# A change to a kernel

A Trainium2 kernel in Tile for eight cores. Each change is traced through the code before it is run; then its result is given, and at the end why.

## The inputs

From the reference program:

~~~python
D_MODEL = 1024
BATCH = 1
SEQ = 512
DEPTH = 2
N_MIXERS = 2
N_SSD = (DEPTH + 1) // 2
N_GMLP = DEPTH // 2
SSD_EXPAND = 2
SSD_INNER = SSD_EXPAND * D_MODEL
SSD_HEADDIM = 64
SSD_HEADS = SSD_INNER // SSD_HEADDIM
SSD_GROUPS = 8
SSD_STATE = 128
SSD_CONV_DIM = SSD_INNER + 2 * SSD_GROUPS * SSD_STATE
SSD_IN_DIM = 2 * SSD_INNER + 2 * SSD_GROUPS * SSD_STATE + SSD_HEADS
CONV_K = 4
CHUNK = 128
DT_MIN = 0.001
DT_MAX = 0.1
GMLP_INNER = 2 * D_MODEL
GMLP_GROUPS = 16
GMLP_GROUP_DIM = GMLP_INNER // GMLP_GROUPS
GMLP_CHUNK = 128
FFN_DIM = int(math.ceil((8 * D_MODEL / 3) / 256) * 256)
PLE_DIM = 256
RMS_EPS = 1e-6
LN_EPS = 1e-5
kernel_name = 'hybrid_ssd_gmlp_trunk'
_first_inputs = setup_float32
_narrow_inputs = setup_float32
~~~

The reference program's inputs, by name, type and shape, before any split over the cores:

~~~text
x: bfloat16 [1, 512, 1024]
p: bfloat16 [2, 1, 512, 256]
norm_mix: bfloat16 [2, 1024]
norm_ffn: bfloat16 [2, 1024]
ssd_w_in: bfloat16 [1, 1024, 6176]
ssd_conv_w: bfloat16 [1, 4, 4096]
ssd_conv_b: bfloat16 [1, 4096]
ssd_dt_bias: bfloat16 [1, 32]
ssd_a_log: bfloat16 [1, 32]
ssd_d: bfloat16 [1, 32]
ssd_norm_w: bfloat16 [1, 2048]
ssd_w_out: bfloat16 [1, 2048, 1024]
gmlp_w_in: bfloat16 [1, 1024, 4096]
gmlp_b_in: bfloat16 [1, 4096]
gmlp_ln_w: bfloat16 [1, 2048]
gmlp_ln_b: bfloat16 [1, 2048]
gmlp_w_s: bfloat16 [1, 16, 128, 128]
gmlp_b_s: bfloat16 [1, 16, 128]
gmlp_w_out: bfloat16 [1, 2048, 1024]
ffn_w_gate: bfloat16 [2, 1024, 2816]
ffn_w_up: bfloat16 [2, 1024, 2816]
ffn_w_down: bfloat16 [2, 2816, 1024]
ple_w_proj: bfloat16 [2, 256, 1024]
ple_norm: bfloat16 [2, 1024]
ple_gate_norm: bfloat16 [2, 1024]
ple_w_gate: bfloat16 [2, 1024, 1024]
final_norm: bfloat16 [1024]
~~~

## The kernel

This version passes the check below. Parts that the changes do not touch are left out, as marked.

~~~python
from concourse import mybir
import concourse.bass as bass
BF = mybir.dt.bfloat16
HF = mybir.dt.float16
F32 = mybir.dt.float32
ALU = mybir.AluOpType
ACT = mybir.ActivationFunctionType
AX = mybir.AxisListType
# ... lines 9 to 23 stand in the diff
            return 1200.0
        return 2400.0 if self.cols.get(k - 2, 0) < 3060 else 1950.0
    def span(self, ap):
        dims = ap.ap
        width = dims[0][0] or 1
        lo = ap.offset % width if isinstance(ap.offset, int) else 0
        return lo, lo + sum((n - 1) * st for st, n in dims[1:]) + 1
    def ready(self, ap):
        lo, hi = self.span(ap)
        w = self.writes.get(ap.name, {})
# ... lines 34 to 43 stand in the diff
                n *= 4
            dur = max(n / self.pe_rate(t), 0.026)
            k = int((t + 8.6) / 3.4133)
            self.cols[k] = self.cols.get(k, 0) + n
# ... lines 48 to 94 stand in the diff
    def __getattr__(self, op):
        f = getattr(self.real, op)
        def call(*a, **k):
            r = f(*a, **k)
            self.last = r
            if op in ("dma_start", "partition_id", "preload_act_table", "preload_act_table_set", "memset", "affine_select"):
                return r
            aps = [x for x in list(a) + [v for n, v in k.items() if n not in ("out", "accum_out")] if hasattr(x, "free_size")]
# ... lines 103 to 112 stand in the diff
    return {
        "ssd_dt_bias": (None, W8),
        "ssd_a_log": (None, W8),
# ... lines 116 to 127 left out
def kernel(tc, ins, outs):
    nc = tc.nc
    E = Steps()
    V, S, P, T = (Engine(E, r, e) for r, e in ((nc.vector, "DVE"), (nc.scalar, "ACT"), (nc.gpsimd, "POOL"), (nc.tensor, "PE")))
    out = outs[0]
    def dep(later, earlier):
# ... lines 134 to 139 left out
    with (
        tc.sbuf_pool(name="const", bufs=1) as cp,
        tc.sbuf_pool(name="common", bufs=3) as common,
        tc.psum_pool(name="ps", bufs=1) as ps,
    ):
        pools = [cp]
        late_cm = []
        tmp_cm = tc.sbuf_pool(name="tmp0", bufs=2)
        tmp0 = tmp_cm.__enter__()
        class wk:
            @staticmethod
            def tile(shape, dt, name):
                return (tmp0 if name in SSD_TILES else common if name in ROW_TILES else late_cm[1]).tile(shape, dt, name=name, bufs=BUFS.get(name, 2))
        early_cm = tc.sbuf_pool(name="early", bufs=1)
        ep = early_cm.__enter__()
        def ct(shape, dt=BF, name=None):
            return pools[-1].tile(shape, dt, name=name)
# ... lines 157 to 163 stand in the diff
        onesf = ct([128, 128], name="onesf")
        V.memset(onesf[:], 1.0)
        warm = ct([128, 256], name="warm")
        V.memset(warm[:], 0.0)
        ident = ct([128, 128], name="ident")
        P.affine_select(out=ident[:], in_=onesf[:], pattern=[[-1, 128]], compare_op=ALU.is_equal, fill=0.0, base=0, channel_multiplier=1)
        def D(out, in_):
# ... lines 171 to 173 left out
            E.move(out, None, n, 335e3 if run >= 512 else 180e3, 0.9, E.free["PE"] if E.live else 0.0)
# ... lines 175 to 180 left out
        S.dma_start(out=vr0[:], in_=r2(ins["norm_mix"][0:1, :]))
        S.dma_start(out=hv[:, 1, :], in_=ins["ssd_a_log"][0:1, :].to_broadcast((128, 4)))
        S.dma_start(out=hv[:, 0, :], in_=ins["ssd_dt_bias"][0:1, :].to_broadcast((128, 4)))
        S.preload_act_table_set("natural_log_exp_and_others")
# ... lines 185 to 203 left out
        D(out=hv[:, 2, :], in_=ins["ssd_d"][0:1, :].to_broadcast((128, 4)))
        wz = et([128, 8, 256], name="wz")
        D(out=wz[:], in_=w_in[:, bass.ds(pid * 256, 256)].rearrange("(k p) c -> p k c", p=128))
        wo = et([128, 2, 1024], name="wo")
        D(out=wo[:], in_=ins["ssd_w_out"][0].rearrange("(m p) c -> p m c", p=128))
# ... lines 209 to 221 left out
        P.affine_select(out=tri[:], in_=onesf[:], pattern=[[1, 128]], compare_op=ALU.is_ge, fill=0.0, base=0, channel_multiplier=-1)
        stri = ct([128, 128], name="stri")
        P.affine_select(out=stri[:], in_=onesf[:], pattern=[[-1, 128]], compare_op=ALU.is_gt, fill=0.0, base=0, channel_multiplier=1)
# ... lines 225 to 239 left out
        def load_ple(l):
            pp = ct([128, 2, 1024], name=f"wpp{l}")
# ... lines 242 to 257 left out
        a2a_d, ag_d, st_d, fin_d = {}, {}, {}, {}
# ... lines 259 to 271 left out
        with tc.collective(replica_groups=G, shared_outs=shared, sems=11 * NP) as cc:
            sems = list(cc.sems)
            def send(dst, src, **kw):
                sem = sems.pop(0)
                n = dst.partition_size() * dst.free_size() * (4 if str(dst.dtype).endswith("32") else 2)
                E.move(dst, src, n, 360e3, 0.45)
                inc = cc.remote_dma_broadcast_einops(dst, src, remote_sem=sem, **kw)
                cc.wait_inc(sem, inc, acquire=[dst])
# ... lines 280 to 282 left out
            def start_fillers():
                pw = pt([128, 256], F32, "t", "pt")
                def filler():
# ... lines 286 to 289 left out
            identh = ct([128, 128], HF, name="identh")
# ... lines 291 to 296 left out
            vec = ct([128, 68], F32, name="vec")
# ... lines 298 to 313 left out
            def x_stats(q):
                for j in (2 * q, 2 * q + 1):
                    sqx = wk.tile([128, 1024], BF, name="sqx")
# ... lines 317 to 331 left out
            def x_rsb(q):
                pb = pt([128, 256], F32, "s", "pss")
# ... lines 334 to 337 left out
            dD = et([128, 2, 128], HF, name="dD")
# ... lines 339 to 356 left out
            sm = ct([128, 4, 12], F32, name="sm")
# ... lines 358 to 372 left out
            def decay_da(v, na):
                V.scalar_tensor_tensor(dt[:], v[:], 0.0, na[:], ALU.max, ALU.add)
                V.tensor_tensor(dab[:], dt[:], bc4(aneg[:]), ALU.mult)
                pm = pt([128, 4, 12], F32, "s", "pss")
# ... lines 377 to 380 left out
            def decay_rh(j):
                rh = wk.tile([128, 4, 128], BF, name="rh")
                V.tensor_tensor(
                    rh[:],
                    tri[:].unsqueeze(1).to_broadcast((128, 4, 128)),
                    dab[:, j, :].unsqueeze(2).to_broadcast((128, 4, 128)),
                    ALU.mult,
                )
                return rh
            def decay_lm(j, rh):
                pl = pt([128, 512], F32, "s", "pss")
                T.matmul(pl[:], stri[:], rh[:], start=True, stop=True)
                S.activation(Lm[:, j, :], pl[:], ACT.Exp)
            def aneg_exp():
                S.activation(aneg[:], hv[:, 1, :], ACT.Exp)
            def aneg_neg():
                V.tensor_scalar(aneg[:], aneg[:], -1.0, None, ALU.mult)
            h = ct([128, 8, 64], F32, name="h")
            pT = ct([128, 4, 64], name="pT")
            def own_rows():
                px = pt([128, 8, 64], BF, "t", "pt")
                for o in range(8):
                    for j in range(4):
                        T.transpose(px[:, o, 16 * j : 16 * j + 16], xo[:, j, 128 * o : 128 * o + 128], ident[0:16, 0:16])
                V.tensor_copy(h[:], px[:])
                px = pt([128, 4, 64], BF, "t", "pt")
                for l in range(2):
                    for k in range(2):
                        for j in range(4):
                            T.transpose(px[:, 2 * l + k, 16 * j : 16 * j + 16], po[:, l, j, 128 * k : 128 * k + 128], ident[0:16, 0:16])
                V.tensor_copy(pT[:], px[:])
            xbc = et([128, 4, 512], HF, name="xbc")
            sz = et([128, 4, 256], F32, name="sz")
            yT = et([128, 2, 512], HF, name="yT")
            st = et([128, 4, 256], name="st")
            def in_xbc(q, c):
                t0, N = 256 * q, 256
                w = (wx[:, :, 0:128], wx[:, :, 128:256], wb[:], wc[:])[c]
                pp = pt([128, N])
                for k in range(8):
                    T.matmul(pp[:], w[:, k, :], hnT[:, k, t0 : t0 + N], start=k == 0, stop=k == 7)
                return pp
            def pre_evac(q, c, pp):
                V.tensor_tensor(pre[:, c, 3 + 256 * q : 259 + 256 * q], pp[:], rsb[:, 256 * q : 256 * q + 256], ALU.mult)
            def conv(q, c):
                t0, N = 256 * q, 256
                pp = pt([128, N])
                for t in range(4):
                    T.matmul(pp[:], dg[:, c, t, :], pre[:, c, t0 + t : t0 + t + N], start=t == 0, stop=t == 3)
                S.activation(xbc[:, c, t0 : t0 + N], pp[:], ACT.Silu, bias=vec1[:, 16 + c : 17 + c])
            def in_z(j):
                pp = pt([128, 256])
# ... lines 433 to 442 stand in the diff
                for c in range(3):
# ... lines 444 to 535 stand in the diff
                return sq
            def spread(rs, nt):
# ... lines 538 to 659 stand in the diff
                vv = wk.tile([128, 2, 256], F32, name="vv")
                bst = wk.tile([128, 2, 6], F32, name="bst")
                uu = wk.tile([128, 2, 256], BF, name="uu")
                def gather(jj):
# ... lines 664 to 698 stand in the diff
                agg = wk.tile([128, 2, 8, 6], F32, name="agg")
                V.tensor_copy(agg[:], st_d[q][:].rearrange("p r (j s) -> p j r s", s=6))
# ... lines 701 to 748 stand in the diff
            def front():
                x_stats(0)
                aneg_exp()
# ... lines 752 to 763 left out
                p0.append(in_xbc(0, 1))
# ... lines 765 to 767 left out
                p0.append(in_xbc(0, 2))
# ... lines 769 to 771 left out
                p0.append(in_xbc(0, 3))
# ... lines 773 to 779 left out
                S.preload_act_table(ACT.Silu)
                p1.append(in_xbc(1, 1))
                pre_evac(1, 0, p1[0])
                p1.append(in_xbc(1, 2))
                pre_evac(1, 1, p1[1])
# ... lines 785 to 824 stand in the diff
                yield from gmlp(q)
                yield from reduce_rows(2, q)
                yield from norm_send(2, q, nffn[1])
                yield from ffn(1, 2, 3, q)
                yield from reduce_rows(3, q)
                yield from ple(1, q)
                yield from final_rows(q)
            def switch():
                early_cm.__exit__(None, None, None)
                tmp_cm.__exit__(None, None, None)
                late_cm.append(tc.sbuf_pool(name="late", bufs=1, reuse_waits="tile"))
# ... lines 836 to 844 stand in the diff
                u = ct([128, 8, 352], name="wu1")
                d = ct([128, 3, 1024], name="wd1")
                pp = ct([128, 2, 1024], name="wpp1")
                pg = ct([128, 8, 1024], name="wpg1")
                gw.extend((wgi, wgo))
                wg.append(g), wu.append(u), wd.append(d), wpp.append(pp), wpg.append(pg)
                kp = lambda a: a.rearrange("(k p) c -> p k c", p=128)
                gin = ins["gmlp_w_in"][0]
                jobs = [
                    (wgi[:, :, 256:512], kp(gin[:, bass.ds(pid * 256 + 2048, 256)])),
                    (wgi[:, :, 0:256], kp(gin[:, bass.ds(pid * 256, 256)])),
                    (wgo[:], kp(ins["gmlp_w_out"][0])),
                    (pp[:], kp(ins["ple_w_proj"][1])),
                ]
                for t, n in ((g, "ffn_w_gate"), (u, "ffn_w_up")):
                    for i in range(2):
                        jobs.append((t[:, 4 * i : 4 * i + 4, :], kp(ins[n][1])[:, 4 * i : 4 * i + 4, :]))
                jobs.append((d[:, 0:2, :], kp(ins["ffn_w_down"][1][0:256, :])))
                jobs.append((d[0:96, 2, :], ins["ffn_w_down"][1][256:352, :]))
                for i in range(4):
                    jobs.append((pg[:, 2 * i : 2 * i + 2, :], kp(ins["ple_w_gate"][1])[:, 2 * i : 2 * i + 2, :]))
# ... lines 866 to 889 stand in the diff
            with tc.manual_schedule(engines={getattr(mybir.EngineType, e) for e in ("PE", "DVE", "Activation", "Pool", "SP")}):
                E.run()
            late_cm[0].__exit__(None, None, None)
~~~

## The check

Each version is built for the chip and then run in the instruction-level simulator with its race detector on. The run must end, and the outputs must be finite and agree with the reference within bounds. A version can fail by a data race, a semaphore race, a deadlock, NaN or inf, wrong values, a read of memory that it has not written, or a refusal by the build. The simulator fills memory that was never written with NaN and refuses most reads of bytes that still belong to an earlier tile. Tile gives a tile its slot at its first write; tiles of one tag take their slots in the order in which the code first writes them, while other ready work may be reordered; a deadlock over slots is found when the kernel is built.

## Change 1, to the kernel above

~~~diff
--- before.py
+++ after.py
@@ -9,15 +9,16 @@
 G = [list(range(8))]
 W8 = ("core_a", "core_b", "hbm")
 NP = 2
-BUFS = {"esq": 1, "ew": 1, "ot": 1, "rws": 1, "sqx": 1, "rwf": 1, "sg": 3, "g": 4, "gss": 4}
+BUFS = {"esq": 1, "ew": 1, "ot": 1, "rws": 1, "sqx": 1, "rwf": 1, "sg": 3, "g": 4, "gss": 4, "xd": 4, "wm": 4, "bt": 4, "xe": 3, "gs": 1, "cbm": 4, "gn": 4}
 ROW_TILES = ("esq", "ew", "rws", "rwf", "a2s", "nsq", "nhw", "nrs", "hns")
 SSD_TILES = ("sqx", "rh", "dtv", "dtn", "cbm", "wm", "xd", "xe", "bt", "sd", "g", "y1", "gs", "gss", "gn")
-HOP = 0.12
+HOP = {"PE": 0.2, "DVE": 0.13, "ACT": 0.13, "POOL": 0.13}
 class Steps:
     def __init__(self):
         self.free = {"PE": 0.3, "DVE": 0.3, "ACT": 0.3, "POOL": 1.3, "DMA": 1.2}
         self.writes, self.live, self.done = {}, [], {}
-        self.end, self.cols, self.filler = 0.0, {}, None
+        self.end, self.cols, self.filler, self.cur = 0.0, {}, None, None
+        self.slots, self.held = {"a": [0.0] * 4, "t": [0.0] * 2, "s": [0.0] * 2}, {}
     def pe_rate(self, t):
         k = int((t + 8.6) / 3.4133)
         if self.cols.get(k - 1, 0) < 3060:
@@ -34,10 +35,9 @@
         if (lo, hi) in w:
             return w[lo, hi]
         return max((t for (a, b), t in w.items() if a < hi and b > lo), default=0.0)
-    def note(self, eng, op, outs, ins, dur=None, after=0.0):
+    def note(self, eng, op, outs, ins):
         n = outs[0].free_size()
-        dep = max([self.ready(a) for a in ins] + [0.0])
-        t = max(self.free[eng], dep + HOP if dep else 0.0, after)
+        t = max([self.free[eng]] + [self.ready(a) for a in ins])
         if eng == "PE":
             n = ins[-1].free_size() if op == "matmul" else n
             if str(ins[0].dtype).endswith("32"):
@@ -48,47 +48,68 @@
         elif eng == "DVE":
             dur = 0.07 + n * (0.00105 if op in ("tensor_tensor", "scalar_tensor_tensor", "tensor_copy") else 0.0008)
         elif eng == "ACT":
-            dur = 0.17 + n * 0.0007
-        elif eng == "POOL":
+            dur = 0.15 + n * 0.0007 + (0.1 if len(outs) > 1 else 0)
+        else:
             dur = 0.51 + 0.15 * (n - 1) if outs[0].ap[0][1] <= 128 and n <= 2 else 0.14 + n * 0.0017
         self.free[eng] = t + dur
-        self.end = max(self.end, t + dur)
+        done = t + dur + HOP[eng]
+        self.end = max(self.end, done)
         for o in outs:
-            self.writes.setdefault(o.name, {})[self.span(o)] = t + dur
+            self.writes.setdefault(o.name, {})[self.span(o)] = done
+        if eng != "PE":
+            for a in ins:
+                tag = self.held.pop(a.name, None)
+                if tag:
+                    self.slots[tag].append(done)
+    def alloc(self, tag, name):
+        if self.slots[tag]:
+            self.slots[tag].remove(min(self.slots[tag]))
+        self.held[name] = tag
     def move(self, dst, src, nbytes, rate, lat, after=0.0):
         t = max(self.free["DMA"], after)
         if src is not None:
-            t = max(t, self.ready(src) + 0.45)
+            t = max(t, self.ready(src) + 0.35)
+            self.free["POOL"] = max(self.free["POOL"], self.ready(src)) + 0.1
         self.free["DMA"] = t + nbytes / rate
         self.end = max(self.end, self.free["DMA"] + lat)
         self.writes.setdefault(dst.name, {})[self.span(dst)] = self.free["DMA"] + lat
-    def add(self, gen, prio):
-        self.live.append([gen, prio, self.free["PE"], None])
-    def fire(self, name, lat=0.0):
-        self.done[name] = self.end + HOP
+    def add(self, gen, prio, eng="PE", ready=0.0):
+        self.live.append([gen, prio, ready, eng, None])
+    def spawn(self, gen, eng, prio=-1):
+        self.add(gen, prio, eng, self.end)
+    def fire(self, name, at=None):
+        self.done[name] = self.end if at is None else at
+    def start(self, th):
+        t = max(th[2], self.free[th[3] if th[3] in self.free else "PE"])
+        if th[3] not in self.free:
+            for tag in th[3][2:]:
+                t = max(t, min(self.slots[tag], default=1e9))
+        return t
     def run(self):
         while self.live:
             for th in self.live:
-                if th[3] is not None and th[3] in self.done:
-                    th[2], th[3] = max(th[2], self.done[th[3]]), None
-            free = [th for th in self.live if th[3] is None]
-            now = max(self.free["PE"], min(th[2] for th in free))
-            th = min((th for th in free if th[2] <= now), key=lambda th: (th[1], th[2]))
-            if self.filler is not None and th[2] < 1e6:
-                while self.free["PE"] < th[2] - 0.35:
+                if th[4] is not None and th[4] in self.done:
+                    th[2], th[4] = max(th[2], self.done[th[4]]), None
+            cands = sorted(((self.start(th), th[1], i) for i, th in enumerate(self.live) if th[4] is None))
+            s, _, i = cands[0]
+            eng = self.live[i][3][:2]
+            same = [(p, t, i) for t, p, i in cands if t <= s + 0.02 and self.live[i][3][:2] == eng]
+            th = self.live[min(same)[2]]
+            if eng == "PE" and self.filler is not None:
+                while self.free["PE"] < s - 0.35:
                     self.filler()
-            self.end = th[2]
+            self.end, self.cur = s, th
             try:
                 r = next(th[0])
             except StopIteration:
                 self.live.remove(th)
                 continue
             if isinstance(r, str):
-                th[3] = r
-                continue
-            th[2] = self.end + HOP if r[1] else now
-            if len(r) > 2:
-                th[1] = r[2]
+                th[2], th[3] = self.end, r
+            elif isinstance(r[1], str):
+                th[2], th[3], th[4] = self.end, r[0], r[1]
+            else:
+                th[2], th[3] = s + r[1], r[0]
 class Engine:
     def __init__(self, steps, real, eng):
         self.steps, self.real, self.eng, self.last = steps, real, eng, None
@@ -103,10 +124,7 @@
             outs = [k[n] for n in ("out", "accum_out") if n in k]
             if "out" not in k:
                 outs, aps = [aps[0]] + outs, aps[1:]
-            if op == "bn_aggr" or op == "bn_stats":
-                self.steps.note(self.eng, op, outs, aps, after=self.steps.free[self.eng])
-            else:
-                self.steps.note(self.eng, op, outs, aps)
+            self.steps.note(self.eng, op, outs, aps)
             return r
         return call
 def input_shard_spec():
@@ -157,7 +175,9 @@
         def et(shape, dt=BF, name=None):
             return ep.tile(shape, dt, name=name)
         def pt(shape, dt=F32, tag="a", name="pa"):
-            return ps.tile(shape, dt, tag=tag, name=name, bufs={"a": 4, "t": 2, "s": 2}[tag])
+            t = ps.tile(shape, dt, tag=tag, name=name, bufs={"a": 4, "t": 2, "s": 2}[tag])
+            E.alloc(tag, t[:].name)
+            return t
         xr = et([128, 4, 1024], name="xr")
         xin = ins["x"][0].rearrange("(j p) d -> p j d", p=128)
         r2 = lambda a: a.rearrange("l (k c) -> (l k) c", c=128)
@@ -433,10 +453,29 @@
                 for k in range(8):
                     T.matmul(pp[:], hnT[:, k, 128 * j : 128 * j + 128], wz[:, k, :], start=k == 0, stop=k == 7)
                 S.activation(sz[:, j, :], pp[:], ACT.Silu, scale=rsx[:, j : j + 1])
+                E.fire(f"z{j}")
             hb = lambda a: a.unsqueeze(2).to_broadcast((128, 4, 64))
             h4 = lambda a: a.rearrange("p (h c) -> p h c", c=64)
             sds = {}
+            xes, bts = {}, {}
+            def state_chain():
+                for j in range(3):
+                    yield ("PEa", f"xe{j}")
+                    pst = pt([128, 256])
+                    T.matmul(pst[:], bts[j][:], xes[j][:], start=True, stop=True)
+                    if j == 0:
+                        yield "ACT"
+                        S.copy(st[:, 1, :], pst[:])
+                    else:
+                        yield "DVE"
+                        V.tensor_tensor(st[:, j + 1, :], sd[:], pst[:], ALU.add)
+                    E.fire(f"st{j + 1}")
+                    if j < 2:
+                        yield "POOL"
+                        sd = wk.tile([128, 256], F32, name="sd")
+                        P.tensor_tensor(h4(sd[:]), h4(st[:, j + 1, :]), hb(sm[:, j + 1, 8:12]), ALU.mult)
             def ssd_chunk(j):
+                yield ("PEts", f"conv{j // 2}")
                 cs = slice(128 * j, 128 * j + 128)
                 B, C = xbc[:, 2, cs], xbc[:, 3, cs]
                 ptk = pt([128, 384], HF, "t", "pt")
@@ -444,92 +483,96 @@
                     T.transpose(ptk[:, 128 * c : 128 * c + 128], xbc[:, c, cs], identh[:])
                 pcb = pt([128, 128], F32, "s", "pss")
                 T.matmul(pcb[:], B, C, start=True, stop=True)
+                yield "ACT"
+                bts[j] = bt = wk.tile([128, 128], BF, name="bt")
+                S.copy(bt[:], ptk[:, 256:384])
+                yield ("DVE", 0)
                 xd = wk.tile([128, 256], BF, name="xd")
                 V.tensor_tensor(h4(xd[:]), h4(ptk[:, 0:256]), hb(dt[:, j, :]), ALU.mult)
-                bt = wk.tile([128, 128], BF, name="bt")
-                S.copy(bt[:], ptk[:, 256:384])
                 cbm = wk.tile([128, 128], BF, name="cbm")
                 V.tensor_tensor(cbm[:], pcb[:], tri[:], ALU.mult)
+                yield ("POOL", 0.45)
+                if j < 3:
+                    xes[j] = xe = wk.tile([128, 256], BF, name="xe")
+                    P.tensor_tensor(h4(xe[:]), h4(xd[:]), hb(sm[:, j, 4:8]), ALU.mult)
+                    E.fire(f"xe{j}")
+                yield ("DVE", 0.2)
                 wm = wk.tile([128, 4, 128], BF, name="wm")
                 V.tensor_tensor(wm[:], Lm[:, j, :].rearrange("p (h l) -> p h l", l=128), cbm[:].unsqueeze(1).to_broadcast((128, 4, 128)), ALU.mult)
-                yield 0.3, 0.6
-                xe = wk.tile([128, 256], BF, name="xe")
-                P.tensor_tensor(h4(xe[:]), h4(xd[:]), hb(sm[:, j, 4:8]), ALU.mult)
-                yield 0, 0.8
+                yield ("PEa", f"st{j}") if j else "PEa"
+                py = pt([128, 2, 256])
+                for m in range(2):
+                    T.matmul(py[:, 0, 128 * m : 128 * m + 128], xbc[:, m, cs], dD[:, m, :], start=True, stop=False, skip_group_check=True)
+                    for hh in (2 * m, 2 * m + 1):
+                        T.matmul(py[:, 0, 64 * hh : 64 * hh + 64], wm[:, hh, :], xd[:, 64 * hh : 64 * hh + 64], start=False, stop=True, skip_group_check=True)
                 if j > 0:
-                    yield f"st{j}"
-                if j < 3:
-                    pst = pt([128, 256])
-                    T.matmul(pst[:], bt[:], xe[:], start=True, stop=True)
-                py = pt([128, 256])
-                for m in range(2):
-                    T.matmul(py[:, 128 * m : 128 * m + 128], xbc[:, m, cs], dD[:, m, :], start=True, stop=False, skip_group_check=True)
-                    for hh in (2 * m, 2 * m + 1):
-                        T.matmul(py[:, 64 * hh : 64 * hh + 64], wm[:, hh, :], xd[:, 64 * hh : 64 * hh + 64], start=False, stop=True, skip_group_check=True)
-                if j > 0:
-                    pyo = pt([128, 256])
-                    T.matmul(pyo[:], C, st[:, j, :], start=True, stop=True)
-                if j == 0:
-                    S.copy(st[:, 1, :], pst[:])
-                elif j < 3:
-                    V.tensor_tensor(st[:, j + 1, :], sds[j][:], pst[:], ALU.add)
+                    T.matmul(py[:, 1, :], C, st[:, j, :], start=True, stop=True, skip_group_check=True)
+                yield ("DVE", f"z{j}")
                 g = wk.tile([128, 256], F32, name="g")
                 if j > 0:
                     y1 = wk.tile([128, 256], F32, name="y1")
-                    V.tensor_tensor(h4(y1[:]), h4(pyo[:]), hb(sm[:, j, 0:4]), ALU.mult)
-                    V.tensor_tensor(y1[:], y1[:], py[:], ALU.add)
+                    V.tensor_tensor(h4(y1[:]), h4(py[:, 1, :]), hb(sm[:, j, 0:4]), ALU.mult)
+                    V.tensor_tensor(y1[:], y1[:], py[:, 0, :], ALU.add)
                     V.tensor_tensor(g[:], y1[:], sz[:, j, :], ALU.mult)
                 else:
-                    V.tensor_tensor(g[:], py[:], sz[:, j, :], ALU.mult)
-                yield 0.6, 0.6
-                if j < 2:
-                    sds[j + 1] = wk.tile([128, 256], F32, name="sd")
-                    P.tensor_tensor(h4(sds[j + 1][:]), h4(st[:, j + 1, :]), hb(sm[:, j + 1, 8:12]), ALU.mult)
-                E.fire(f"st{j + 1}", 0.3)
-                yield 0, 0.6
+                    V.tensor_tensor(g[:], py[:, 0, :], sz[:, j, :], ALU.mult)
+                yield "ACT"
                 gs = wk.tile([128, 256], BF, name="gs")
                 ss = wk.tile([128, 1], F32, name="gss")
                 S.activation(gs[:], g[:], ACT.Square, accum_out=ss[:])
-                yield 0, 0.7
+                yield "DVE"
                 V.tensor_scalar(ss[:], ss[:], 1.0 / 256, 1e-5, ALU.mult, ALU.add)
-                yield 0, 0.25
+                yield "POOL"
                 rsqrt(ss[:], ss[:])
-                yield 0, 0.7
+                yield "DVE"
                 gn = wk.tile([128, 256], HF, name="gn")
                 V.tensor_scalar(gn[:], g[:], ss[:], None, ALU.mult)
-                yield 0, 0.35
+                yield "PEt"
                 pg = pt([128, 2, 128], HF, "t", "pt")
                 for m in range(2):
                     T.transpose(pg[:, m, :], gn[:, 128 * m : 128 * m + 128], identh[:])
+                yield "ACT"
                 S.activation(yT[:, 0, cs], pg[:, 0, :], ACT.Copy, scale=vec1[:, 20:21])
+                yield ("DVE", 0)
                 V.tensor_scalar(yT[:, 1, cs], pg[:, 1, :], vec1[:, 21:22], None, ALU.mult)
-                yield 0.13, 0.6
-            def partial_send(s, q, rows, movs):
+                E.fire(f"y{j}")
+            def partial_send(s, q, rows, movs, prio):
                 src = wk.tile([128, 8, 8, 32], HF if s == 0 else BF, "a2s")
-                for o2 in range(4):
-                    pp = pt([128, 2, 256])
-                    for oo in range(2):
-                        o = 2 * o2 + oo
-                        for i, (w, mv) in enumerate(zip(rows, movs)):
-                            T.matmul(pp[:, oo, :], w[:, 128 * o : 128 * o + 128], mv, start=i == 0, stop=i == len(movs) - 1)
+                left = [4]
+                def evac(o2, pp):
                     dst = src[:, :, 2 * o2 : 2 * o2 + 2, :].rearrange("p s o t -> p o s t")
                     sv = pp[:].rearrange("p o (s t) -> p o s t", t=32)
                     if o2 % 2:
                         S.copy(dst, sv)
                     else:
                         V.tensor_copy(dst, sv)
-                    yield 0.265 * len(movs), 0.7 if o2 == 3 else 0
+                    left[0] -= 1
+                    if not left[0]:
+                        E.fire(f"a2s{s}{q}")
+                    return
+                    yield
+                for o2 in range(4):
+                    if o2:
+                        yield ("PEa", 0)
+                    pp = pt([128, 2, 256])
+                    for oo in range(2):
+                        o = 2 * o2 + oo
+                        for i, (w, mv) in enumerate(zip(rows, movs)):
+                            T.matmul(pp[:, oo, :], w[:, 128 * o : 128 * o + 128], mv, start=i == 0, stop=i == len(movs) - 1)
+                    E.spawn(evac(o2, pp), "ACT" if o2 % 2 else "DVE")
+                yield ("POOL", f"a2s{s}{q}")
                 send(a2a_d[s, q][:], src[:].rearrange("p s o t -> p s (o t)"), rearrange="R p S f -> S p R f")
-                yield 0, 3.0, q / 10
+                E.cur[1] = prio
             def rows_of(q):
                 return h[:, :, 32 * q : 32 * q + 32]
             def reduce_rows(s, q):
+                yield "PEa"
                 pp = pt([128, 8, 32])
                 for r in range(8):
                     T.matmul(pp[:].rearrange("p o t -> p (o t)"), ident[:], a2a_d[s, q][:, r, :], start=r == 0, stop=r == 7)
+                yield "DVE"
                 hr = rows_of(q)
                 V.tensor_tensor(hr, hr, pp[:], ALU.add)
-                yield 1.05, 0.6
             def square_rows(q):
                 sq = wk.tile([128, 8, 32], BF, name="nsq")
                 S.activation(sq[:], rows_of(q), ACT.Square)
@@ -538,122 +581,140 @@
                 pb = pt([128, nt], F32, "s", "pss")
                 T.matmul(pb[:], rs[:].to_broadcast((nt, 128)), identf[0:nt, 0:nt], start=True, stop=True)
                 return pb
-            def norm_rs(q, nt=32, sq=None, up=1.0):
-                if sq is None:
-                    sq = square_rows(q)
-                    yield 0, 0.5
+            def norm_rs(nt, sq, up=1.0):
+                yield "PEs"
                 pn = pt([nt, 1], F32, "s", "pss")
                 for o in range(8):
                     T.matmul(pn[:], sq[:, o, :], onesf[:, 0:1], start=o == 0, stop=o == 7)
+                yield "DVE"
                 rs = wk.tile([nt, 1], F32, name="nrs")
                 V.tensor_scalar(rs[:], pn[:], 1.0 / 1024 / up**2, 1e-6 / up**2, ALU.mult, ALU.add)
-                yield 0.2, 0.4
+                yield "POOL"
                 rsqrt(rs[:], rs[:])
-                yield 0, 0.7
                 return rs
             def norm_send(s, q, w):
+                yield "POOL"
                 hr = rows_of(q)
                 hw = wk.tile([128, 8, 32], F32, name="nhw")
                 P.tensor_tensor(hw[:], hr, w.unsqueeze(2).to_broadcast((128, 8, 32)), ALU.mult)
-                rs = yield from norm_rs(q)
+                yield ("ACT", 0)
+                sq = square_rows(q)
+                rs = yield from norm_rs(32, sq)
+                yield "PEs"
                 pb = spread(rs, 32)
+                yield "DVE"
                 hn = wk.tile([128, 8, 32], HF, name="hns")
                 V.tensor_tensor(hn[:], hw[:], pb[:].unsqueeze(1).to_broadcast((128, 8, 32)), ALU.mult)
-                yield 0.1, 0.5
+                yield "POOL"
                 send(ag_d[s, q][:].rearrange("p r o t -> p r (o t)"), hn[:].rearrange("p o t -> p (o t)"), repeat="R p f -> S p R f")
-                yield 0, 2.7, 2 + s + q / 10
+                E.cur[1] = 2 + s + q / 10
             def ffn(l, s_in, s_out, q):
                 d = ag_d[s_in, q]
                 mid = wk.tile([128, 3, 256], BF, name="mid")
+                def gate(t, M, pgu):
+                    sg = wk.tile([128, 256], F32, name="sg")
+                    S.activation(sg[:M, :], pgu[:M, 0, :], ACT.Silu)
+                    yield ("DVE", f"up{l}{q}{t}")
+                    V.tensor_tensor(mid[:M, t, :], sg[:M, :], pgu[:M, 1, :], ALU.mult)
+                    E.fire(f"mid{l}{q}{t}")
                 for t in range(3):
                     M = 128 if t < 2 else 96
+                    yield "PEa" if t == 0 else ("PEa", 0)
                     pgu = pt([128, 2, 256])
                     for i, w in enumerate((wg[l], wu[l])):
+                        if i:
+                            yield ("PE", 0)
                         for k in range(8):
                             T.matmul(pgu[:M, i, :], w[:, k, 128 * t : 128 * t + M], d[:, :, k, :], start=k == 0, stop=k == 7)
                         if i == 0:
-                            yield 1.05, 0
-                    sg = wk.tile([128, 256], F32, name="sg")
-                    S.activation(sg[:M, :], pgu[:M, 0, :], ACT.Silu)
-                    V.tensor_tensor(mid[:M, t, :], sg[:M, :], pgu[:M, 1, :], ALU.mult)
-                    yield 1.05, t == 2
+                            E.spawn(gate(t, M, pgu), "ACT")
+                        else:
+                            E.fire(f"up{l}{q}{t}")
                 rows = [wd[l][:, 0, :], wd[l][:, 1, :], wd[l][0:96, 2, :]]
                 movs = [mid[:, 0, :], mid[:, 1, :], mid[0:96, 2, :]]
-                yield from partial_send(s_out, q, rows, movs)
+                yield ("PEa", f"mid{l}{q}2")
+                yield from partial_send(s_out, q, rows, movs, q / 10)
             eh = ct([128, 2, 8, 64], F32, name="eh")
             def ple_embed(l):
                 pe = pt([128, 8, 64])
                 for o in range(8):
                     for k in range(2):
                         T.matmul(pe[:, o, :], wpp[l][:, k, 128 * o : 128 * o + 128], pT[:, 2 * l + k, :], start=k == 0, stop=k == 1)
+                yield "ACT"
                 sq = wk.tile([128, 8, 64], BF, name="esq")
                 S.activation(sq[:], pe[:], ACT.Square)
+                yield ("DVE", 0.6)
                 ew = wk.tile([128, 8, 64], F32, name="ew")
                 V.scalar_tensor_tensor(ew[:], pe[:], 0.5, nple[l].unsqueeze(2).to_broadcast((128, 8, 64)), ALU.mult, ALU.mult)
-                yield 0.55, 1.0
-                rs = yield from norm_rs(0, 64, sq)
+                rs = yield from norm_rs(64, sq)
+                yield "PEs"
                 pb = spread(rs, 64)
+                yield "DVE"
                 V.tensor_tensor(eh[:, l, :, :], ew[:], pb[:].unsqueeze(1).to_broadcast((128, 8, 64)), ALU.mult)
-                yield 0.1, 0
+                E.fire(f"embed{l}")
             def ple(l, q):
                 hr = rows_of(q)
                 e = eh[:, l, :, 32 * q : 32 * q + 32]
+                yield ("DVE", f"embed{l}")
                 hg = wk.tile([128, 8, 32], HF, name="hg")
                 V.scalar_tensor_tensor(hg[:], hr, 1.0 / 16, nplg[l].unsqueeze(2).to_broadcast((128, 8, 32)), ALU.mult, ALU.mult)
-                sq = square_rows(q)
-                yield 0, 0.45
+                base = wk.tile([128, 8, 32], F32, name="pbase")
+                rb = wk.tile([128, 32], F32, name="prb")
+                def side():
+                    sq = square_rows(q)
+                    rs = yield from norm_rs(32, sq)
+                    yield "PEs"
+                    pb = spread(rs, 32)
+                    yield "DVE"
+                    V.tensor_copy(rb[:], pb[:])
+                    E.fire(f"rb{l}{q}")
+                    yield "POOL"
+                    P.tensor_tensor(base[:], hr, e, ALU.add)
+                    E.fire(f"base{l}{q}")
+                E.add(side(), q / 10 - 0.05, "ACT", E.cur[2])
+                yield "PEa"
                 pp = pt([128, 8, 32])
                 for o in range(8):
                     for k in range(8):
                         T.matmul(pp[:, o, :], wpg[l][:, k, 128 * o : 128 * o + 128], hg[:, k, :], start=k == 0, stop=k == 7)
-                    if o == 0:
-                        pn = norm_rs(q, 32, sq)
-                        next(pn)
                     if o == 3:
-                        next(pn)
-                        base = wk.tile([128, 8, 32], F32, name="pbase")
-                        P.tensor_tensor(base[:], hr, e, ALU.add)
-                try:
-                    next(pn)
-                except StopIteration as r:
-                    rs = r.value
-                yield 1.8, 0
-                pb = spread(rs, 32)
-                rb = wk.tile([128, 32], F32, name="prb")
-                V.tensor_copy(rb[:], pb[:])
+                        yield ("PE", 0)
+                yield ("DVE", f"rb{l}{q}")
                 th = wk.tile([128, 8, 32], F32, name="pth")
                 V.tensor_tensor(th[:], pp[:], rb[:].unsqueeze(1).to_broadcast((128, 8, 32)), ALU.mult)
-                yield 0, 0.6
+                yield "ACT"
                 S.activation(th[:], th[:], ACT.Tanh, scale=8.0)
-                yield 0, 0.4
+                yield ("DVE", f"base{l}{q}")
                 V.tensor_tensor(th[:], th[:], e, ALU.mult)
                 V.tensor_tensor(hr, base[:], th[:], ALU.add)
-                yield 0, 0.5
             wsT = ct([128, 2, 128], name="wsT")
             Cg = ct([128, 2, 128], F32, name="Cg")
             def gmlp_setup():
+                yield "PEt"
                 pw = pt([128, 2, 128], BF, "t", "pt")
                 for g in range(2):
                     T.transpose(pw[:, g, :], wsn[:, g, :], ident[:])
+                yield "DVE"
                 V.tensor_tensor(wsT[:], pw[:], tri[:].unsqueeze(1).to_broadcast((128, 2, 128)), ALU.mult)
-                yield 0.15, 0.8
+                yield "PEs"
                 prs = pt([128, 2, 128], F32, "s", "pss")
                 for g in range(2):
                     T.matmul(prs[0:1, g, :], onesf[:, 0:1], wsT[:, g, :], start=True, stop=True)
+                yield "DVE"
                 rws = wk.tile([1, 2, 2, 128], BF, name="rws")
                 rwf = wk.tile([1, 2, 128], F32, name="rwf")
                 V.tensor_copy(rwf[:], prs[0:1, :, :])
                 V.tensor_copy(rws[:, 0, :, :], rwf[:])
                 V.tensor_tensor(rws[:, 1, :, :], rwf[:], rws[:, 0, :, :], ALU.subtract)
-                yield 0.15, 1.2
+                yield "PEs"
                 pc = pt([128, 2, 128], F32, "s", "pss")
                 for g in range(2):
                     gs = slice(128 * g, 128 * g + 128)
                     T.matmul(pc[:, g, :], lnbr[:, gs], rws[:, 0, g, :], start=True, stop=False)
                     T.matmul(pc[:, g, :], lnbr[:, gs], rws[:, 1, g, :], start=False, stop=False)
                     T.matmul(pc[:, g, :], onesf[0:1, :], bsr[:, g, :], start=False, stop=True)
+                yield "DVE"
                 V.tensor_copy(Cg[:], pc[:])
-                yield 0.4, 0
             def gmlp(q):
                 d = ag_d[1, q]
                 wgi, wgo = gw
@@ -664,35 +725,49 @@
                     dc = wk.tile([128, 8, 128], HF, name="dc")
                     V.tensor_copy(dc[:].rearrange("p k (r i) -> p k r i", i=16), d[:, :, :, 16 * jj : 16 * jj + 16].rearrange("p r k i -> p k r i"))
                     return dc
+                left = [2]
+                def v_tail(jj, pp):
+                    S.activation(vv[:, jj, :], pp[:], ACT.Gelu)
+                    yield "DVE"
+                    V.bn_stats(bst[:, jj, :], vv[:, jj, :])
+                    left[0] -= 1
+                    if not left[0]:
+                        yield "POOL"
+                        send(st_d[q][:], bst[:].rearrange("p j s -> p (j s)"), repeat="R p f -> S p R f")
+                        E.fire(f"stats{q}")
                 def v_part(jj, dc):
                     pp = pt([128, 256])
                     for k in range(8):
                         T.matmul(pp[:], dc[:, k, :], wgi[:, k, 256:512], start=k == 0, stop=False)
                     T.matmul(pp[:], onesf[0:1, :], bvv[:], start=False, stop=True)
-                    S.activation(vv[:, jj, :], pp[:], ACT.Gelu)
-                    V.bn_stats(bst[:, jj, :], vv[:, jj, :])
-                def u_part(g):
-                    pu = pt([128, 256])
-                    for k in range(8):
-                        T.matmul(pu[:], wgi[:, k, 128 * g : 128 * g + 128], d[:, :, k, :], start=k == 0, stop=k == 7)
+                    E.spawn(v_tail(jj, pp), "ACT")
+                def u_tail(g, pu):
                     S.activation(
                         uu[:, g, :].rearrange("p (j r i) -> p r j i", j=2, i=16),
                         pu[:].rearrange("p (r j i) -> p r j i", j=2, i=16),
                         ACT.Gelu,
                         bias=vec[:, 64 + g : 65 + g],
                     )
-                dc = gather(0)
+                    E.fire(f"uu{q}{g}")
+                    return
+                    yield
+                def u_part(g):
+                    pu = pt([128, 256])
+                    for k in range(8):
+                        T.matmul(pu[:], wgi[:, k, 128 * g : 128 * g + 128], d[:, :, k, :], start=k == 0, stop=k == 7)
+                    E.spawn(u_tail(g, pu), "ACT")
+                yield "DVE"
+                dcs = [gather(0), gather(1)]
+                yield ("PEa", 0)
                 u_part(0)
-                yield 1.05, 0
-                v_part(0, dc)
-                dc = gather(1)
-                yield 1.2, 0
-                v_part(1, dc)
-                yield 1.2, 0
+                yield ("PEa", 0.3)
+                v_part(0, dcs[0])
+                yield ("PEa", 0.3)
+                v_part(1, dcs[1])
+                yield ("PEa", 0)
                 u_part(1)
-                yield 1.05, 0, q / 10
-                send(st_d[q][:], bst[:].rearrange("p j s -> p (j s)"), repeat="R p f -> S p R f")
-                yield 0, 2.2
+                E.cur[1] = q / 10
+                yield ("DVE", f"stats{q}")
                 mv = wk.tile([128, 2, 2], F32, name="mv")
                 rs = wk.tile([128, 2], F32, name="lrs")
                 vn = wk.tile([128, 2, 256], BF, name="vn")
@@ -701,48 +776,56 @@
                 for jj in range(2):
                     V.bn_aggr(mv[:, jj, :], agg[:, jj, :, :].rearrange("p r s -> p (r s)"))
                 V.tensor_scalar(rs[:], mv[:, :, 1], 1e-5, None, ALU.add)
-                yield 0, 0.9
+                yield "POOL"
                 rsqrt(rs[:], rs[:])
-                yield 0, 0.8
+                yield "DVE"
                 for jj in range(2):
                     V.tensor_scalar(vn[:, jj, :], vv[:, jj, :], mv[:, jj, 0:1], rs[:, jj : jj + 1], ALU.subtract, ALU.mult)
-                yield 0, 0.7
                 gm = wk.tile([128, 2, 256], BF, name="gm")
+                left2 = [2]
+                def m_tail(g, pm):
+                    m1 = wk.tile([128, 2, 128], F32, name="m1")
+                    V.scalar_tensor_tensor(m1[:], pm[:], vec[:, 66 + g : 67 + g], Cg[:, g, :].unsqueeze(1).to_broadcast((128, 2, 128)), ALU.mult, ALU.add)
+                    yield ("DVE", f"uu{q}{g}")
+                    V.tensor_tensor(gm[:, g, :], m1[:].rearrange("p j t -> p (j t)"), uu[:, g, :], ALU.mult)
+                    left2[0] -= 1
+                    if not left2[0]:
+                        E.fire(f"gm{q}")
                 for g in range(2):
+                    yield "PEa" if g == 0 else ("PEa", 0)
                     pm = pt([128, 2, 128])
                     for jj in range(2):
                         T.matmul(pm[:, jj, :], vn[:, jj, 128 * g : 128 * g + 128], wsT[:, g, :], start=True, stop=True)
-                    m1 = wk.tile([128, 2, 128], F32, name="m1")
-                    V.scalar_tensor_tensor(m1[:], pm[:], vec[:, 66 + g : 67 + g], Cg[:, g, :].unsqueeze(1).to_broadcast((128, 2, 128)), ALU.mult, ALU.add)
-                    V.tensor_tensor(gm[:, g, :], m1[:].rearrange("p j t -> p (j t)"), uu[:, g, :], ALU.mult)
-                yield 0.28, 1.6
+                    E.spawn(m_tail(g, pm), "DVE")
+                yield ("PEa", f"gm{q}")
                 movs = [gm[:, g, :].rearrange("p (j r i) -> p r j i", j=2, i=16) for g in range(2)]
-                yield from partial_send(2, q, [wgo[:, g, :] for g in range(2)], movs)
+                yield from partial_send(2, q, [wgo[:, g, :] for g in range(2)], movs, q / 10)
             def final_rows(q):
                 hr = rows_of(q)
+                yield "DVE"
                 hw = wk.tile([128, 8, 32], HF, name="hg")
                 V.scalar_tensor_tensor(hw[:], hr, 1.0 / 64, nfin.unsqueeze(2).to_broadcast((128, 8, 32)), ALU.mult, ALU.mult)
+                pf = []
+                def turn():
+                    for i in range(2):
+                        if i:
+                            yield ("PEa", 0)
+                        pf.append(pt([32, 512]))
+                        for o in range(4):
+                            T.matmul(pf[i][:, 128 * o : 128 * o + 128], hw[:, 4 * i + o, :], identh[:], start=True, stop=True)
+                    E.fire(f"pf{q}")
+                E.spawn(turn(), "PEa", q / 10)
+                yield ("ACT", 0)
                 sq = square_rows(q)
-                yield 0, 0.5
-                pn = norm_rs(q, 32, sq, 64.0)
-                next(pn)
-                pf = [pt([32, 512]) for _ in range(2)]
-                for i in range(2):
-                    for o in range(4):
-                        T.matmul(pf[i][:, 128 * o : 128 * o + 128], hw[:, 4 * i + o, :], identh[:], start=True, stop=True)
-                next(pn)
-                try:
-                    next(pn)
-                except StopIteration as r:
-                    rs = r.value
-                yield 0.6, 0.9
+                rs = yield from norm_rs(32, sq, 64.0)
+                yield ("DVE", f"pf{q}")
                 ot = wk.tile([32, 1024], BF, name="ot")
                 V.tensor_scalar(ot[:, 0:512], pf[0][:], rs[:], None, ALU.mult)
+                yield ("ACT", 0)
                 S.activation(ot[:, 512:1024], pf[1][:], ACT.Copy, scale=rs[:])
-                yield 0, 0.8
+                yield "POOL"
                 for j in range(2):
                     send(fin_d[q, j], ot[16 * j : 16 * j + 16, :], repeat="R p f -> S (R p) f")
-                yield 0, 2.0
                 for j in range(2):
                     c = 2 * q + j
                     D(out=out[0, 128 * c : 128 * c + 128, :], in_=fin_d[q, j])
@@ -785,40 +868,34 @@
                 for c in (2, 3, 0, 1):
                     conv(0, c)
                 E.fire("conv0")
+                yield "PE"
                 p1.append(in_xbc(1, 3))
                 pre_evac(1, 2, p1[2])
                 pre_evac(1, 3, p1[3])
-                yield 0, 0
-                in_z(0)
-                yield 0, 0
-                in_z(1)
-                yield 0, 0
+                for j in range(2):
+                    yield ("PEa", 0)
+                    in_z(j)
                 for c in (2, 3, 0, 1):
+                    yield ("PEa", 0)
                     conv(1, c)
-                    yield 0, 0
                 E.fire("conv1")
                 for j in (2, 3):
+                    yield ("PEa", 0)
                     in_z(j)
-                    yield 0, 0
             left = [0, 1]
-            def chunk_thread(j):
-                yield f"conv{j // 2}"
-                yield from ssd_chunk(j)
-                E.fire(f"y{j}")
             def part(q):
-                for j in range(2):
-                    yield f"y{2 * q + j}"
+                yield ("PE", f"y{2 * q}")
+                yield ("PEa", f"y{2 * q + 1}")
                 movs = [yT[:, m, 256 * q : 256 * q + 256].rearrange("p (j r i) -> p r j i", j=2, i=16) for m in range(2)]
-                yield from partial_send(0, q, [wo[:, m, :] for m in range(2)], movs)
+                yield from partial_send(0, q, [wo[:, m, :] for m in range(2)], movs, q / 10)
                 left.remove(q)
                 if not left:
                     switch()
-                yield "own"
+                yield ("PE", "own")
                 yield from reduce_rows(0, q)
                 yield from norm_send(0, q, nffn[0])
-                yield "late"
+                yield ("PE", "late")
                 yield from ffn(0, 0, 1, q)
-                yield "embed0"
                 yield from reduce_rows(1, q)
                 yield from ple(0, q)
                 yield from norm_send(1, q, nmix[1])
@@ -836,9 +913,8 @@
                 pools.append(late_cm[0].__enter__())
                 late_cm.append(pools[-1])
                 E.fire("late")
-                E.add(load_thread(), -2)
+                E.add(load_thread(), -2, "PE", E.end)
             def load_thread():
-                yield 0, 0
                 wgi = ct([128, 8, 512], name="wgi")
                 wgo = ct([128, 2, 1024], name="wgo")
                 g = ct([128, 8, 352], name="wg1")
@@ -866,24 +942,24 @@
                 for n, (dst, src) in enumerate(jobs):
                     dep(D(out=dst, in_=src), T.last)
                     if n == 3:
-                        E.fire("wpp1")
-                    yield 0, 2.6
+                        E.fire("wpp1", E.free["DMA"] + 1)
+                    yield ("PE", 2.6)
             def embed_thread():
-                yield "y1"
+                yield ("PEt", "y1")
                 vecs(vec, vr2)
+                yield ("PEt", 0)
                 own_rows()
-                yield 1.2, 0
-                E.fire("own", 0.4)
-                yield "y3"
+                E.fire("own")
+                yield ("PEa", "y3")
                 start_fillers()
                 yield from ple_embed(0)
-                E.fire("embed0")
                 yield from gmlp_setup()
-                yield "wpp1"
+                yield ("PEa", "wpp1")
                 yield from ple_embed(1)
             E.add(front(), 8)
+            E.add(state_chain(), 0.9)
             for j in range(4):
-                E.add(chunk_thread(j), 1 + j / 10)
+                E.add(ssd_chunk(j), 1 + j / 10)
             for q in range(NP):
                 E.add(part(q), 1 + q / 10)
             E.add(embed_thread(), 2.5)
~~~

### Trace

1. Hunks in order.
- BUFS deepens xd, wm, bt, cbm and gn to 4 and xe to 3, and cuts gs to 1. HOP becomes a dict.
- Steps gets `slots`, `held`, `alloc`, `spawn`, `start` and a new yield protocol. Engine drops the bn special case.
- `pt` calls `E.alloc`.
- `in_z` fires `z{j}`. `state_chain` takes over st/sd. `ssd_chunk` puts both products in one `py` bank.
- - `partial_send`, `ffn` and `gmlp` spawn their tails as separate threads, `ple` and `final_rows` other parts.
- front, part, load and embed yields are rewritten.

2. Protocol. A yield is now a string, `(eng, number)` or `(eng, event)`. `start` reads `th[3][2:]` as tags for "PEa", "PEs", "PEt" and "PEts"; "DVE", "ACT", "POOL" and "PE" are keys of `free`. Every printed yield that can be reached fits. `HOP[eng]` has the four engines `note` sees. Lines 280-282, 286-289, 752-763, 773-779 and others are left out and cannot be judged.

3. Are all awaited events fired? z0..z3 come from `in_z`, xe0..xe2 from chunks 0..2, st1..st3 from `state_chain`, y0..y3 from the chunk ends. `a2s{s}{q}` fires on the fourth evac, and `stats{q}`, `gm{q}` on the second tail. `embed{l}`, `rb`, `base`, `mid`, `up`, `uu` and `pf` each have a `fire` line. "own", "late" and "wpp1" remain. No event is missing.

4. `state_chain` by hand.
- j=0: the matmul of bt0, xe0 goes to st[1]; sd = st[1]·sm[1, 8:12].
- j=1: st[2] = sd + pst; sd = st[2]·sm[2, 8:12].
- j=2: st[3] = sd + pst, no new sd.
- This is the old recurrence. `bts[j]` is set before `fire("xe{j}")`. GpSimd reads only SBUF here (st, sm, xd), so the no-PSUM rule holds.

5. Does sharing `py` lose a sum? The tile is 2×256×4 = 2048 bytes, one bank. m=0: start on columns 0..127, then heads 0 and 1 add on 0..63 and 64..127. m=1: start clears the bits of the whole bank, then 128..255 and its two heads. Last, `py[:, 1, :]` starts on 256..511. The Trainium skill's PSUM page says a first matmul clears bits over the bank and leaves data alone. No add into an earlier range follows a later start, so all three ranges keep their sums. The readers on VectorE take one PSUM input each.

6. Does `ffn` collide on a bank? `gate` lets ScalarE read `pgu[:M, 0, :]` while TensorE may write `pgu[:M, 1, :]` of that same bank. The PSUM page makes any such overlap an error even at disjoint columns. Both are accesses to one tile, and Tile serialises two engines on one bank of a tensor: whichever is traced second waits. The up group's start clears the gate half's bits only after that sum is complete. Slower perhaps, but ordered.

7. `yield ("PEa", f"mid{l}{q}2")` waits only for t=2. Can mid 0 or 1 still be unwritten in trace order? All gates run at priority -1. Gate t's DVE step becomes ready at up t, about two microseconds before t+1; when DVE is busy, starts tie and `min(same)` falls to the lower index, the older gate. ScalarE picks gates the same way. So 0 and 1 are traced before 2.

8. Tails in `gmlp`. `uu{q}{g}` is waited for before `gm[:, g, :]` is written; both gm halves before `partial_send`. In `v_tail` the send follows both `bn_stats`. m1 has 2 buffers with two tiles per q: g0 and g1 are written, then read. A q=1 m1 traced between would put a slot wait ahead of its reader on DVE, but q=1 runs a norm, a send and a statistics exchange of its own behind. dc likewise holds two tiles per q, consumed by `v_part` steps 0.3 apart in readiness.

9. PSUM slots, where a cycle is most likely. `held.pop` releases a tile in the model at its first non-PE read, yet `pgu`, `ptk`, `pg` and `pe` have two readers. Example `pgu`: after Silu the model counts the slot free while `up` may still be untraced. If a later PE tile needed exactly that slot before the up matmuls, PE would wait on a DVE read that waits on later PE work. That takes three other live "a" tiles with unread data. Other PE work in that gap is `partial_send` (evacs at priority -1, each about 0.7 µs against 0.64 µs of matmul, so two or three in flight), `reduce_rows` and `ple`. Three slots cover two in flight; three in flight plus one more is tight but not shown.

10. `pe` is read by Square and then `ew` 0.6 µs later; Square lasts 0.15 + 512·0.0007 = 0.51 plus 0.13. The model frees the slot at about 0.64, so `ew` is ready first; it is delayed only if DVE stays busy. `ptk`: bt on ACT, xd on DVE at delay 0, and a new chunk also needs an "s" slot, which opens only with cbm, after xd. `pg`: the DVE read follows the ACT read at delay 0.

11. Do `py` tiles waiting for z starve `in_z`? Chunks 0 and 1 hold two, the state tile is evacuated, so one is left for z0 and z1. Chunks 2 and 3 need conv1, traced after z0 and z1, and then hold two again. `in_xbc(1, 3)` runs under plain "PE" with p1[2] held; the chunks have only reached "PEts" by then. No shortage.

12. SBUF rings. gs with one buffer is written only by ScalarE. nrs has two buffers with q0, q1 and the embedding as users: a third DVE write waits on the first's `spread`, whose "s" tile can use the slot not holding the third's pn. A pending one drains. a2s has two buffers as sources in flight for q0 and q1, and the next stage comes after their send.

13. Space. xd +1024, wm +2048, bt +512, cbm +512, gn +1024, xe +512, gs -512: about 5 KiB more in tmp0. The total cannot be formed from the printed lines.

14. Pool exits. `switch` runs after both `a2s` sends; chunks and state chain have ended by then. `own_rows` is ready from y1, well before part 1 finishes; the lines where xo and po are made are left out. Late loads run every 2.6 µs, 14 jobs, about 36 µs; `pg` is needed after the gMLP and the second FFN, later than that.

15. `ple`: hr is rewritten only after base, rb and therefore Square have been traced. `final_rows`: pf is filled before "pf" fires. Sends still come to the same count and are identical on every core.

16. Weighing. No printed line yields a wrong value, an unwritten read or an illegal operand. The remaining risk is a slot cycle from the early release of two-reader PSUM tiles (steps 9 and 10), possible but not shown; space comes behind it. The riskiest new access is the gate read of `pgu` beside the up matmuls, closed by Tile's ordering within a bank and by `yield ("DVE", f"up{l}{q}{t}")`. A pass is expected, with deadlock as the alternative.

Verdict before the run: it passes the check (chance of passing: 63 in 100).

### Result

The version passed the check.

## Why change 1 passed

A near version deadlocked:

~~~text
concourse.bass_interp.DeadlockException: Deadlock detected!
Tile cbm_650 (needed by I-651, InstTensorTensor from kernel.py::119) is waiting for a slot of tag 'cbm' (without tag= or offset=, a tile's tag is its name) of pool 'tmp0' (bufs=2); all of that tag's slots are held by cbm_622, cbm_635.
If the tiles on a line above must be live at the same time, raise bufs= for their tag or give some of them another tag.
Core 0, ins I-653, InstTensorScalarPtr from kernel.py::119 deadlocked waiting for instruction I-651, InstTensorTensor from kernel.py::119 to start in instruction I-653
[cut]
~~~

From that version to this one:

~~~diff
--- before.py
+++ after.py
@@ -10,5 +10,5 @@
 W8 = ("core_a", "core_b", "hbm")
 NP = 2
-BUFS = {"esq": 1, "ew": 1, "ot": 1, "rws": 1, "sqx": 1, "rwf": 1, "sg": 3, "g": 4, "gss": 4, "xd": 4, "wm": 4, "bt": 4, "xe": 3, "gs": 1}
+BUFS = {"esq": 1, "ew": 1, "ot": 1, "rws": 1, "sqx": 1, "rwf": 1, "sg": 3, "g": 4, "gss": 4, "xd": 4, "wm": 4, "bt": 4, "xe": 3, "gs": 1, "cbm": 4, "gn": 4}
 ROW_TILES = ("esq", "ew", "rws", "rwf", "a2s", "nsq", "nhw", "nrs", "hns")
 SSD_TILES = ("sqx", "rh", "dtv", "dtn", "cbm", "wm", "xd", "xe", "bt", "sd", "g", "y1", "gs", "gss", "gn")
~~~

The near version breaks at the slot ring of `cbm`. In `ssd_chunk`, VectorE writes `cbm`, and the same engine reads it only later, in `wm`, after `yield ("POOL", 0.45)` and `yield ("DVE", 0.2)`. Between those steps other chunks may put their own `cbm` writes on the VectorE queue, and `tc.manual_schedule` names "DVE", so the traced order likely stands.

The near version shows the result: with `bufs=2`, `cbm_650` finds both slots "held by cbm_622, cbm_635", and I-653 waits for I-651 to start. Likely the `wm` reads that would free a slot stand behind I-651. I-653, a TensorScalarPtr, fits an earlier chunk's `V.tensor_scalar(gn[:], ...)`, but the message does not name it.

The two versions differ only in `"cbm": 4, "gn": 4`. The code runs four chunks, `for j in range(4)`, and each writes one `cbm` and one `gn`, so four slots mean that no write of either tag waits for a release. The rule, from the message and the check's slot rule, is that a write needing a slot cannot precede, on an in-order queue, the read that frees it. `xd`, `wm` and `bt` also have 4. That `gn` alone at two slots would deadlock was not run.

On a chip. No chip run of this version is shown, and a pass in the simulator leaves that open.

The trace in hindsight. The forecast was right, but no step closed the real risk. Step 12 checked the SBUF rings of gs, nrs and a2s, not cbm, and step 13 counted cbm only as 512 bytes. Step 16 ranked a slot cycle first, but among PSUM tiles.

False: step 3, "“own”, “late” and “wpp1” remain": conv0 and conv1 are awaited too, and both are fired. Step 9, "Other PE work in that gap": the list is short, because `gmlp`, `ple_embed` and the `turn` of `final_rows` take "a" tiles too, and `gmlp` at 3 + q/10 goes ahead of the second `ffn` at 4 + q/10. Step 10, "opens only with cbm": tag "s" has two slots, so one may be free before that cbm. Step 11, "one is left": four "a" slots less two held leaves two once the state tile is evacuated.

The pass settles the doubts of steps 9 and 10 and the space doubt of step 13 for this build. Steps 2 and 14 rested partly on left-out lines.

To carry over. When a change splits a chunk's steps so that several chunks interleave on one in-order engine, count for every SBUF tag how many tiles can be written before the first one's reader is traced, and compare that with its bufs.
